# A change to a kernel

A Trainium2 kernel in raw Bass. Each change is traced through the code before it is run; then its result is given, and at the end why.

## The inputs

From the reference program:

~~~python
D_MODEL = 1024
BATCH = 1
SEQ = 512
DEPTH = 2
DEC_BATCH = 8
DEC_SEQ = 8
PAST_LEN = 2048
PAGE_SIZE = 128
HEAD_DIM = 64
MIX_WIDTH = D_MODEL
NSA_HEADS = 8
NSA_KV_HEADS = 2
NSA_GROUP = NSA_HEADS // NSA_KV_HEADS
NSA_WIDTH = NSA_HEADS * HEAD_DIM
KV_W = NSA_KV_HEADS * HEAD_DIM
CONV_CH = MIX_WIDTH - NSA_WIDTH
N_BRANCH = 3
CMP_BLOCK = 32
CMP_STRIDE = 16
CMP_HIDDEN = 128
SEL_BLOCK = 64
N_SELECT = 16
WINDOW = 512
CONV_WIDTH = 31
D_FF = 2816
FFN_CONV_WIDTH = 3
ROPE_THETA = 10000.0
EPS = 1e-6
Q_BLOCK = 128
GATE_COLS = NSA_HEADS * N_BRANCH
IN_COLS = NSA_WIDTH + 6 * KV_W + GATE_COLS + 2 * CONV_CH
kernel_name = "hymba_nsa_conformer_convffn_step"
~~~

The reference program's inputs, by name, type and shape:

~~~text
x_prompt: float32 [1, 512, 1024]
x_sample: float32 [8, 8, 1024]
cache_k_cmp: float32 [2, 160, 128, 2, 64]
cache_v_cmp: float32 [2, 160, 128, 2, 64]
cache_k_slc: float32 [2, 160, 128, 2, 64]
cache_v_slc: float32 [2, 160, 128, 2, 64]
state_k_win: float32 [2, 8, 512, 2, 64]
state_v_win: float32 [2, 8, 512, 2, 64]
state_conv: float32 [2, 8, 30, 512]
state_ffn_conv: float32 [2, 8, 2, 2816]
page_table: int32 [8, 16]
attn_norm: float32 [2, 1024]
w_in: float32 [2, 1024, 2328]
q_norm: float32 [2, 64]
k_norm: float32 [2, 3, 64]
kc_norm: float32 [2, 64]
cmp_pos: float32 [2, 32, 64]
cmp_w1_k: float32 [2, 2048, 128]
cmp_w2_k: float32 [2, 128, 64]
cmp_w1_v: float32 [2, 2048, 128]
cmp_w2_v: float32 [2, 128, 64]
conv_w: float32 [2, 31, 512]
conv_b: float32 [2, 512]
conv_ln_g: float32 [2, 512]
conv_ln_b: float32 [2, 512]
w_out: float32 [2, 1024, 1024]
ffn_norm: float32 [2, 1024]
w_up: float32 [2, 1024, 5632]
ffn_conv_w: float32 [2, 3, 2816]
ffn_conv_b: float32 [2, 2816]
w_down: float32 [2, 2816, 1024]
~~~

## The kernel

This version passes the check below. Parts that the changes do not touch are left out, as marked.

~~~python
from collections import defaultdict
from contextlib import ExitStack
import concourse.bass as bass
import numpy as np
from concourse import mybir
F32 = mybir.dt.float32
BF16 = mybir.dt.bfloat16
I32 = mybir.dt.int32
U32 = mybir.dt.uint32
ALU = mybir.AluOpType
ACT = mybir.ActivationFunctionType
X = mybir.AxisListType.X
ds = bass.ds
P = 128
DM, SEQ, DEPTH, DB, DS, PAST, PAGE = 1024, 512, 2, 8, 8, 2048, 128
HD, NH, NKV, G = 64, 8, 2, 4
CC = 512
DFF = 2816
WIN, CW, FW = 512, 31, 3
NSEL, SELB = 16, 64
CH = 128
EPS = 1e-6
SCALE = HD ** -0.5
NEG = -1e30
NS = DB * DS
NT = SEQ + NS
HN = NT // 2
KD = DM // P
CT = CC // P
FT = DFF // P
QKVC = NH * HD + 6 * NKV * HD + 3 * NH
NCH = 4
CHW = QKVC // NCH
TT = [(0, P), (1, P), (2, P), (3, P), (4, NS)]
NPOOL = DB * (PAST // PAGE) * 5 // 4
CHUNK = 16
NPAIR = CHUNK // 2
NCS = (PAST - 32) // CHUNK + 1
NCP = (SEQ - 32) // CHUNK + 1
NBLK = PAST // SELB
NCAND = NBLK - 2
NPICK = NSEL - 3
XSEG = CW - 1 + DS
XS0 = CW - 1 + SEQ
XW = XS0 + DB * XSEG
FSEG = FW - 1 + DS
FS0 = FW - 1 + SEQ
FWD = FS0 + DB * FSEG
FO_W = FWD - (FW - 1)
KVB = NH * HD
GB0 = KVB + 6 * P
def host_tables():
# ... lines 53 to 80 left out
    lower = np.tile((np.arange(NCAND)[None, :] < np.arange(NCAND)[:, None]).astype(f).reshape(1, -1), (64, 1))
# ... lines 82 to 87 left out
TAIL = XW - XS0
def host_layouts(a):
# ... lines 90 to 101 left out
    def cols(name, n):
        return a[name].reshape(DEPTH, n, P).transpose(0, 2, 1)
# ... lines 104 to 115 left out
    def blocks(name):
        return a[name].reshape(DEPTH, NPOOL, 8, 8, 2, NKV, HD).transpose(0, 1, 4, 6, 2, 3, 5)
    kvc = np.stack([blocks("cache_k_cmp"), blocks("cache_v_cmp")], 5).reshape(DEPTH, NPOOL, P, 256)
    ksT = a["cache_k_slc"].reshape(DEPTH, NPOOL, 8, 16, NKV, HD).transpose(0, 1, 4, 5, 3, 2).reshape(DEPTH, NPOOL, P, P)
    kwT = a["state_k_win"].reshape(DEPTH, DB, P, 4, NKV, HD).transpose(0, 1, 4, 5, 3, 2).reshape(DEPTH, DB, P, WIN)
    return {"x": xT, "w_qkv": qkv.reshape(DEPTH, NCH, P, KD * CHW), "w_glu": glu.reshape(DEPTH, 2 * CT, P, KD * P),
            "w_out": w_out.reshape(DEPTH, KD, P, KD * P), "w_up": w_up.reshape(DEPTH, 2 * FT, P, KD * P),
            "w_down": w_down.reshape(DEPTH, KD, P, FT * P), "w1": w1.reshape(DEPTH, P, 4096), "par": par,
            "hist": hist.reshape(DEPTH, P, CT * TAIL), "kvc": kvc, "ksT": ksT, "kwT": kwT,
            "cache_v_slc": a["cache_v_slc"], "state_k_win": a["state_k_win"], "state_v_win": a["state_v_win"],
            "page_table": a["page_table"]}
def build(nc, I, O):
    ctx = ExitStack()
    with ctx:
        def sb(name, shape, dt=F32):
            return ctx.enter_context(nc.sbuf_tensor(name, shape, dt))
        xT = sb("xT", [P, KD, NT])
        catT = sb("catT", [P, KD, NT])
        XC = sb("XC", [P, CT, XW])
        WR = sb("WR", [P, 4, KD, P])
        rA = sb("rA", [P, KD * NT])
        rB = sb("rB", [P, 2 * FT * P])
        rC = sb("rC", [P, FT * NT])
# ... lines 139 to 143 left out
        seen = sb("seen", [P, 4])
        winm = sb("winm", [64, WIN])
        newm = sb("newm", [64, DS])
        ov = sb("ov", [P, NCAND])
# ... lines 148 to 152 left out
        MS = sb("MS", [P, 5 * 14])
        RS = sb("RS", [P, 5 * 14])
        KM = sb("KM", [P, 4])
        nhalf = sb("nhalf", [P, 14])
        KN = sb("KN", [P, P])
        QB = sb("QB", [P, DB, 64])
        GR = sb("GR", [64, DB * 3])
        st = sb("st", [P, 2 * 16])
        MX = sb("MX", [64, P + 64])
# ... lines 162 to 167 left out
        ps = ctx.enter_context(nc.psum_tensor("ps", [P, 8, 512], F32))
        PV, FP = par[:, PV0:FP0], par[:, FP0:GN0]
        Gn, kcg, w2 = par[:, GN0:KG0], par[:, KG0:W20], par[:, W20:PARW]
        hT = rA[:, :].rearrange("p (k n) -> p k n", k=KD)
        WD = rB[:, :].rearrange("p (s n) -> p s n", s=2)
        Z = rC[:, 0:5 * QKVC].rearrange("p (t c) -> p t c", t=5)
        o = 5 * QKVC
        QT = rC[:, o:o + G * NT].rearrange("p (g n) -> p g n", g=G)
        o += G * NT
        KT = rC[:, o:o + 2 * NT].rearrange("p (b n) -> p b n", b=2)
# ... lines 178 to 181 left out
        CX = [rC[:, o + 254 * i:o + 254 * (i + 1)] for i in range(2)]
        CG = [rC[:, o + 508 + 254 * i:o + 508 + 254 * (i + 1)] for i in range(2)]
        o += 1728
        KcT = [rC[:, o + P * i:o + P * (i + 1)] for i in range(3)]
        Vc = [rC[:, o + P * (3 + i):o + P * (4 + i)] for i in range(3)]
        thl = [rC[:, 4096 + 576 * i:4672 + 576 * i] for i in range(2)]
        DG = rD[:, 0:CW * P]
        kvc = [rD[:, 0:4096], rC[:, 0:4096]]
        actT = rC[:, :].rearrange("p (f n) -> p f n", f=FT)
        lowf = catT[0:64, 0:2, :].rearrange("p k n -> p (k n)")[:, 0:NCAND * NCAND]
        SQ = [rA[:, 896 * i:896 * (i + 1)] for i in range(2)]
        R1, R2 = rA[:, 1792:2688], rA[:, 2688:3584]
        PTX = [rA[:, 3584 + 512 * i:4096 + 512 * i] for i in range(2)]
        PB = [rA[:, 1056 * i:1056 * (i + 1)] for i in range(2)]
        PT = [rA[:, 2112 + 1152 * i:2112 + 1152 * (i + 1)].rearrange("p (k n) -> p k n", k=9) for i in range(2)]
        S = rA[0:64, 0:2704]
        KwT, vwin = rA[:, 2704:3216], rA[:, 3216:3728]
        VN = rA[0:DS, 3728:3984]
        ksT, vsl = rB[:, 0:2048], rB[:, 2048:4096]
        PTS = rB[:, 4096:4096 + 23 * 64].rearrange("p (k n) -> p k n", k=23)
        w1 = [rD[:, 4096 + 2048 * i:6144 + 2048 * i].rearrange("p (j m) -> p j m", j=16) for i in range(2)]
        sq2 = [rD[:, 576 * i:576 * (i + 1)] for i in range(2)]
        nrs = rD[:, 1152:1728]
        gth = [rD[:, 2304 + 576 * i:2880 + 576 * i] for i in range(2)]
        GBf = [rD[:, 594 * i:594 * (i + 1)] for i in range(2)]
        gcf = [rD[:, 1188 + 594 * i:1782 + 594 * i] for i in range(2)]
        thf = [rD[:, 2376 + 594 * i:2970 + 594 * i] for i in range(2)]
        upf = [rD[:, 3564 + 576 * i:4140 + 576 * i] for i in range(2)]
        FS = rD[:, 4716:4716 + FT * 18].rearrange("p (f n) -> p f n", f=FT)
        gates_dram = nc.dram_tensor("gates_scratch", (NS, 24), F32, kind="Internal").ap()
        names = ("x_in0 x_in1 x_in2 x_in3 const_in pages_in const_ok idx_made setup par_in hist_in w1_in uc_out "
                 "wr_in0 wr_in1 wr_in2 wr_in3 wd_in0 wd_in1 unit_made z_made z_kept down_made sq_made sq_summed mu_made "
                 "var_made std_made h_made glu_gate glu_done conv_made diag_made pe_conv_made pe_conv_kept mu_taken "
                 "ln_made ln_tanh conv_done head_sq head_ms head_rs qk_done kv_out gates_out gates_in tr_made tr_kept "
                 "posb_made posb_kept kv_in xt_tr xt_cp hid_made cmp_in cmp_half cmp_th cmp_g cmp_out kn_sq kn_ms kn_rs kn_made "
                 "kct_made kct_kept vct_kept sc_made masked exped p_ready pt_made pt_kept o_made o_kept ks_in vs_in "
                 "win_in pv_done qb_made small_made slc_made win_made cmp_max cmp_exp pc_ready pct_made pct_kept "
                 "imp_made w_masked s_masked s_exped s_ready st_made st_kept s_kept x_upd ff_kept gb_ready gc_done "
                 "fs_saved ff_tanh act_done gb_zero ff_out y_out bulk_out dve_step").split()
        sh = {n: ctx.enter_context(nc.semaphore(n)) for n in names}
        def counter():
            seen_of = defaultdict(int)
            def count(name, k=1):
                seen_of[name] += k
                return sh[name], seen_of[name]
            return seen_of, count
        def halves(ap):
            return ap.rearrange("p (a n) -> p a n", a=2)
        def flat(ap):
            return ap.rearrange("p a n -> p (a n)")
        block = ctx.enter_context(nc.Block())
        @block.sync
        def _(sp):
            seen_of, count = counter()
            def ring(s, src):
                seen_of["unit_made"] += 1
                if seen_of["unit_made"] > 4:
                    sp.wait_ge(sh["unit_made"], seen_of["unit_made"] - 4)
                sp.dma_start(flat(WR[:, s]), src).then_inc(sh[f"wr_in{s}"], 16)
            def qkv(l, ch):
                sp.dma_start(WD[:, ch % 2, 0:KD * CHW], I["w_qkv"][l, ch]).then_inc(sh[f"wd_in{ch % 2}"], 16)
            def pages(b):
                return [sp.value_load(pgs[0:1, b * 16 + g:b * 16 + g + 1], min_val=0, max_val=NPOOL - 1) for g in range(16)]
            def fetch_cmp(l, b):
                for g, page in enumerate(pages(b)):
                    sp.dma_start(kvc[b % 2][:, 256 * g:256 * (g + 1)],
                                 I["kvc"][l, ds(page, 1)].rearrange("a p e -> (a p) e")).then_inc(sh["kv_in"], 16)
            def fetch_keys(l, b):
                for g, page in enumerate(pages(b)):
                    sp.dma_start(ksT[:, P * g:P * (g + 1)],
                                 I["ksT"][l, ds(page, 1)].rearrange("a p e -> (a p) e")).then_inc(sh["ks_in"], 16)
            def down(l, m):
                sp.dma_start(WD[:, m % 2], I["w_down"][l, m]).then_inc(sh[f"wd_in{m % 2}"], 16)
            for i in range(4):
                sp.dma_start(xT[:, 2 * i:2 * i + 2, :], I["x"][:, 2 * i:2 * i + 2, :]).then_inc(sh[f"x_in{i}"], 16)
            sp.dma_start(pgs[:, :], I["page_table"].rearrange("b m -> (b m)").rearrange("(a n) -> a n", a=1)).then_inc(sh["pages_in"], 16)
            for l in range(DEPTH):
                for s in range(4):
                    ring(s, I["w_glu"][l, s])
                if l:
                    sp.wait_ge(*count("down_made", KD))
# ... lines 263 to 267 left out
                for s in range(4):
                    ring(s, I["w_glu"][l, 4 + s])
                for ch in range(2, NCH):
                    sp.wait_ge(*count("z_made", 5))
                    qkv(l, ch)
                sp.wait_ge(*count("z_made", 10))
                sp.wait_ge(*count("glu_done", CT))
                sp.dma_start(O["uc"][l], XC[:, :, SEQ:XW]).then_inc(sh["uc_out"], 16)
                for s in range(4):
                    ring(s, I["w_out"][l, s])
                sp.wait_ge(sh["pages_in"], 16)
                sp.wait_ge(*count("pe_conv_made"))
                fetch_cmp(l, 0)
                fetch_keys(l, 0)
                sp.wait_ge(*count("conv_made", CT - 1))
                sp.wait_ge(*count("uc_out", 16))
                if l + 1 < DEPTH:
                    sp.dma_start(XC[:, :, XS0:XW], I["hist"][l + 1].rearrange("p (c n) -> p c n", c=CT)).then_inc(sh["hist_in"], 16)
                sp.wait_ge(*count("o_kept", 32))
                sp.wait_ge(*count("kv_out", 16 * 12))
                sp.wait_ge(*count("gates_out", 16))
                sp.wait_ge(*count("hid_made", 4))
                fetch_cmp(l, 1)
                for b in range(DB):
                    seen_of["pv_done"] += 1
                    if seen_of["pv_done"] > 1:
                        sp.wait_ge(sh["pv_done"], seen_of["pv_done"] - 1)
                    sp.dma_start(KwT, I["kwT"][l, b]).then_inc(sh["win_in"], 16)
                    sp.dma_start(vwin, I["state_v_win"][l, b].rearrange("(p j) h d -> p (j h d)", j=4)).then_inc(sh["win_in"], 16)
                    sp.dma_start(VN[:, 0:P], O["s_v_slc"][l, b].rearrange("s h d -> s (h d)")).then_inc(sh["win_in"], 16)
                    sp.dma_start(VN[:, P:2 * P], O["s_v_win"][l, b, WIN - DS:WIN].rearrange("s h d -> s (h d)")).then_inc(sh["win_in"], 16)
                    sp.wait_ge(*count("slc_made"))
                    if b + 1 < DB:
                        fetch_keys(l, b + 1)
                        sp.wait_ge(*count("hid_made", 2))
                    if b + 2 < DB:
                        fetch_cmp(l, b + 2)
                sp.wait_ge(sh["pv_done"], seen_of["pv_done"])
                for m in range(2):
                    down(l, m)
                for s in range(4):
                    ring(s, I["w_out"][l, 4 + s])
                for n in range(2 * FT):
                    ring(n % 4, I["w_up"][l, n])
                if l + 1 < DEPTH:
                    sp.wait_ge(*count("act_done", FT))
                    sp.dma_start(par[:, :], I["par"][l + 1]).then_inc(sh["par_in"], 16)
                for m in range(2, KD):
                    sp.wait_ge(sh["down_made"], l * KD + m - 1)
                    down(l, m)
# ... lines 318 to 322 left out
        def _(pool):
            seen_of, count = counter()
            pool.memset(ones[:, :], 1.0).then_inc(sh["const_ok"], 1)
            pool.memset(nhalf[:, :], -0.5).then_inc(sh["const_ok"], 1)
            pool.memset(flat(QB[:, :, :]), 0.0).then_inc(sh["const_ok"], 1)
            pool.memset(XC[:, :, 0:CW - 1], 0.0).then_inc(sh["const_ok"], 1)
            pool.wait_ge(sh["const_ok"], 4)
            pool.wait_ge(sh["idx_made"], 3)
            def gather(dst, src, col, sem):
                off = bass.IndirectOffsetOnAxis(ap=col, axis=0)
                pool.indirect_dma_start(dst, None, src, off).then_inc(sh[sem], 16)
            def chunks(l, b):
                return idx[:, l * DB + b:l * DB + b + 1]
            def gather_values(l, b):
                gather(vsl, I["cache_v_slc"].rearrange("l n (c j) h d -> (l n c) (j h d)", j=CHUNK), chunks(l, b), "vs_in")
            def key_rsqrt(nb):
                pool.wait_ge(*count("kn_ms"))
                pool.tensor_tensor(KM[0:nb, 2:4], KM[0:nb, 0:2], nhalf[0:nb, 0:2], ALU.pow).then_inc(sh["kn_rs"], 1)
            order = ("k_cmp", "v_cmp", "k_slc", "v_slc", "k_win", "v_win")
            def layer(l):
# ... lines 343 to 348 left out
                pool.wait_ge(*count("qk_done", 5))
                for n, name in enumerate(order):
                    pool.dma_start(O["p_" + name][l].rearrange("a (t p) h d -> p (a t) (h d)", p=P),
                                   Z[:, 0:4, KVB + n * P:KVB + (n + 1) * P]).then_inc(sh["kv_out"], 16)
                for n, name in enumerate(order):
                    src = Z[0:NS, 4, KVB + n * P:KVB + (n + 1) * P]
                    dst = O["s_" + name][l] if n < 4 else O["s_" + name][l, :, WIN - DS:WIN]
                    pool.dma_start(dst.rearrange("b s h d -> b s (h d)"), src).then_inc(sh["kv_out"], 16)
                pool.dma_start(gates_dram, Z[0:NS, 4, GB0:GB0 + 24]).then_inc(sh["gates_out"], 16)
# ... lines 358 to 363 left out
                if l == 0:
                    for d, s in (("s_k_win", "state_k_win"), ("s_v_win", "state_v_win")):
                        pool.dma_start(O[d].rearrange("l b w h d -> (l b) (w h d)")[:, 0:(WIN - DS) * P],
                                       I[s].rearrange("l b w h d -> (l b) (w h d)")[:, DS * P:WIN * P]).then_inc(sh["bulk_out"], 16)
                pool.wait_ge(*count("kv_out", 16 * 12))
                for b in range(DB - 1):
                    key_rsqrt(NCS)
                    pool.wait_ge(*count("pv_done"))
                    gather_values(l, b + 1)
                pool.wait_ge(*count("pv_done"))
                pool.wait_ge(*count("h_made", 2 * KD))
                for i in range(2):
# ... lines 376 to 391 left out
        def _(pe):
# ... lines 393 to 395 left out
            def square_sum(k, bank, bufs, n):
                pe.wait_ge(*count("sq_made"))
                for hf in range(2):
                    ins = mm(ps[:, bank + hf, 0:HN], ones[:, :], bufs[k % 2][:, hf * HN:(hf + 1) * HN], start=k == 0, stop=k == n - 1)
                ins.then_inc(sh["sq_summed"], 1)
            def unit(w, rhs, bank, K=KD, each=None):
                for k in range(K):
                    if each:
                        pe.wait_ge(*count(each))
                    for hf in range(2):
                        ins = mm(ps[:, bank + hf, 0:HN], w[:, k * P:(k + 1) * P], rhs[:, k, hf * HN:(hf + 1) * HN],
                                 start=k == 0, stop=k == K - 1)
                return ins
            def ring_unit(n, rhs, bank, each=None):
                pe.wait_ge(*count(f"wr_in{n % 4}", 16))
                return unit(flat(WR[:, n % 4]), rhs, bank, each=each)
            def glu(l):
                for n in range(2 * CT):
                    if n % 2 == 0 and n >= 4:
                        pe.wait_ge(*count("glu_done"))
                    ring_unit(n, hT, 2 * (n % 4), "h_made" if n == 0 else None).then_inc(sh["unit_made"], 1)
                pe.wait_ge(*count("glu_done", 2))
# ... lines 418 to 463 left out
            def second(n, nb, out, pick):
                pe.wait_ge(*count("cmp_g"))
                for h in range(2):
                    ins = mm(out[:, h * HD:(h + 1) * HD], pick(CG[n], h), w2[:, n * HD:(n + 1) * HD], start=True, stop=True)
                ins.then_inc(sh["cmp_out"], 1)
            def prompt_pick(cg, h):
                return cg[:, h * NCP:(h + 1) * NCP]
            def sample_pick(cg, h):
                return cg[:, 0:2 * NCS].rearrange("p (c h) -> p c h", h=2)[:, :, h]
            def keys_T(nb, bank):
                pe.wait_ge(*count("kn_made"))
                tr(ps[:, bank, 384:384 + nb], KN[0:nb, :], ident[0:nb, 0:nb]).then_inc(sh["kct_made"], 1)
            def prompt_compress(l):
# ... lines 477 to 480 left out
                for n in range(2):
                    pe.wait_ge(*count("xt_cp"))
                    xt = PTX[n].rearrange("p (j h r) -> p j h r", j=NPAIR, h=2)
                    for j in range(16):
                        ins = mm(ps[:, 4 + 3 * n, 0:2 * NCP].rearrange("p (h r) -> p h r", h=2), w1[n][:, j, :],
                                 xt[:, j % NPAIR, :, j // NPAIR:j // NPAIR + NCP], start=j == 0, stop=j == 15)
                    ins.then_inc(sh["hid_made"], 1)
                for n in range(2):
                    second(n, NCP, ps[0:NCP, 4 + 3 * n, 256:384], prompt_pick)
# ... lines 490 to 492 left out
            def hidden(b, n):
                src = kvc[b % 2]
                if n == 0:
                    pe.wait_ge(*count("kv_in", 256))
                for j in range(16):
                    o = n * 16 + (j % NPAIR) * 2
                    rhs = src.rearrange("p (c e) -> p c e", e=32)[:, j // NPAIR:j // NPAIR + NCS, o:o + 2]
                    ins = mm(ps[:, 4 + 3 * n, 0:2 * NCS].rearrange("p (c h) -> p c h", h=2), w1[n][:, j, :], rhs,
                             start=j == 0, stop=j == 15)
                ins.then_inc(sh["hid_made"], 1)
            def sample_second(n):
                second(n, NCS, ps[0:NCS, 4 + 3 * n, 256:384], sample_pick)
            def prompt(l):
                def scores(u):
                    g, h, t = u // 8, u // 4 % 2, u % 4
                    if u >= 1:
                        pe.wait_ge(*count("masked"))
                    n = (t + 1) * P
                    hp = slice(HD * h, HD * (h + 1))
                    q = QT[hp, g, t * P:(t + 1) * P]
                    mm(ps[:, u % 2, 0:n], q, KT[hp, 0, 0:n], start=True, stop=True)
                    mm(ps[:, 2 + u % 2, 0:n], q, KT[hp, 1, 0:n], start=True, stop=True)
                    mm(ps[:, 4, 64 * (u % 2):64 * (u % 2) + NCP], q, KcT[2][hp, 0:NCP], start=True, stop=True).then_inc(sh["sc_made"], 1)
                def turn_p(u):
                    t = u % 4
                    pb = PB[u % 2]
                    pe.wait_ge(*count("p_ready"))
                    for e, (o, cnt) in enumerate(((0, t + 1), (512, t + 1), (1024, 1))):
                        seen_of["pt_kept"] += 1
                        if seen_of["pt_kept"] > 2:
                            pe.wait_ge(sh["pt_kept"], seen_of["pt_kept"] - 2)
                        for k in range(cnt):
                            w = P if e < 2 else NCP
                            ins = tr(ps[0:w, 6 + (3 * u + e) % 2, k * P:(k + 1) * P], pb[:, o + k * P:o + k * P + w], ident[:, :])
                        ins.then_inc(sh["pt_made"], 1)
                def weigh(u, base):
                    t = u % 4
                    pt = PT[u % 2]
                    pe.wait_ge(sh["pt_kept"], base + 3 * u + 3)
                    seen_of["o_kept"] += 1
                    if seen_of["o_kept"] > 1:
                        pe.wait_ge(sh["o_kept"], seen_of["o_kept"] - 1)
                    out = ps[:, 5, (u % 2) * P:(u % 2 + 1) * P]
                    for k in range(t + 1):
                        mm(out, Z[:, k, KVB + 3 * P:KVB + 4 * P], pt[:, k, :], start=k == 0, stop=False)
                        mm(out, Z[:, k, KVB + 5 * P:KVB + 6 * P], pt[:, 4 + k, :], start=False, stop=False)
                    mm(out, Vc[2][0:NCP, :], pt[0:NCP, 8, :], start=False, stop=True).then_inc(sh["o_made"], 1)
                base = seen_of["pt_kept"]
                scores(0)
# ... lines 542 to 551 left out
            def decode(l):
                rows = ps[0:64]
                def selected(b, n):
                    return mm(rows[:, n, :].rearrange("p (t g s) -> p t g s", t=4, g=16), QB[:, b, :],
                              ksT.rearrange("p (g t s) -> p t g s", g=16, t=16)[:, 4 * n:4 * n + 4], start=True, stop=True)
                pe.wait_ge(*count("qb_made"))
                for b in range(DB):
                    new = slice(SEQ + b * DS, SEQ + (b + 1) * DS)
                    pe.wait_ge(*count("ks_in", 256))
                    selected(b, 0)
                    selected(b, 1)
                    if b:
                        pe.wait_ge(*count("vct_kept"))
                        pe.wait_ge(*count("kct_kept"))
                    mm(rows[:, 7, 0:DS], QB[:, b, :], KT[:, 0, new], start=True, stop=True)
                    mm(rows[:, 7, DS:2 * DS], QB[:, b, :], KT[:, 1, new], start=True, stop=True)
                    mm(rows[:, 5, 16:16 + NCS], QB[:, b, :], KcT[b % 2][:, 0:NCS], start=True, stop=True).then_inc(sh["small_made"], 1)
                    pe.wait_ge(*count("win_in", 64))
                    mm(rows[:, 6, :], QB[:, b, :], KwT, start=True, stop=True).then_inc(sh["win_made"], 1)
                    selected(b, 2)
                    seen_of["s_kept"] += 1
                    if seen_of["s_kept"] > 1:
                        pe.wait_ge(sh["s_kept"], seen_of["s_kept"] - 1)
                    selected(b, 3).then_inc(sh["slc_made"], 1)
                    pe.wait_ge(*count("pc_ready"))
                    mm(ps[0:NCS, 5, 256:320], S[:, 2576:2576 + NCS], grp[:, :], start=True, stop=True).then_inc(sh["pct_made"], 1)
                    pe.wait_ge(*count("pct_kept"))
                    mm(rows[:, 5, 320:320 + NCAND], PcT[0:NCS, :], ov[0:NCS, :], start=True, stop=True).then_inc(sh["imp_made"], 1)
                    if b + 1 < DB:
                        hidden(b + 1, 0)
                        hidden(b + 1, 1)
# ... lines 583 to 587 left out
                            o, w = ((j * P, P) if j < 16 else (2056 + (j - 16) * P, P) if j < 20
                                    else (2048, DS) if j == 20 else (2568, DS) if j == 21 else (2576, NCS))
                            ins = tr(out[0:w], S[:, o:o + w], ident[0:64, 0:64])
                        ins.then_inc(sh["st_made"], 1)
                    if b + 1 < DB:
                        sample_second(0)
                    pe.wait_ge(*count("st_kept", 3))
                    pe.wait_ge(*count("vs_in", 16))
                    out = ps[:, 3, 0:64]
                    for j in range(16):
                        mm(out, vsl[:, j * P:(j + 1) * P], PTS[:, j, :], start=j == 0, stop=False)
                    for j in range(4):
                        mm(out, vwin[:, j * P:(j + 1) * P], PTS[:, 16 + j, :], start=False, stop=False)
                    for n in range(2):
                        mm(out, VN[:, n * P:(n + 1) * P], PTS[0:DS, 20 + n, :], start=False, stop=False)
                    mm(out, Vc[b % 2][0:NCS, :], PTS[0:NCS, 22, :], start=False, stop=True).then_inc(sh["pv_done"], 1)
                    if b + 1 < DB:
                        sample_second(1)
                        keys_T(NCS, 4)
                pe.wait_ge(sh["s_kept"], seen_of["s_kept"])
                pe.wait_ge(*count("conv_done", 4))
            def mix(l):
                for n in range(KD):
                    if n >= 3:
                        pe.wait_ge(*count("x_upd"))
                    ring_unit(n, catT, 2 * (n % 3)).then_inc(sh["unit_made"], 1)
                    if n:
                        square_sum(n - 1, 6, sq2, KD)
                square_sum(KD - 1, 6, sq2, KD)
                pe.wait_ge(*count("x_upd", 3))
            def expand(l):
                for n in range(2 * FT):
                    if n >= 4:
                        pe.wait_ge(*count("ff_kept"))
                    ring_unit(n, hT, 2 * (n % 4), "h_made" if n == 0 else None).then_inc(sh["unit_made"], 1)
                pe.wait_ge(*count("ff_kept", 4))
                pe.wait_ge(*count("fs_saved", FT))
            def contract(l):
                last = l == DEPTH - 1
                for m in range(KD):
# ... lines 628 to 630 left out
                    if m == 0:
                        for f in range(FT):
                            pe.wait_ge(*count("act_done"))
                            for hf in range(2):
                                ins = mm(ps[:, hf, 0:HN], WD[:, 0, f * P:(f + 1) * P], actT[:, f, hf * HN:(hf + 1) * HN],
                                         start=f == 0, stop=f == FT - 1)
                    else:
# ... lines 638 to 668 left out
        def _(act):
            seen_of, count = counter()
            def copy(out, in_):
                return act.activation(out, in_, ACT.Copy)
            act.dma_start(par[:, :], I["par"][0]).then_inc(sh["par_in"], 16)
            act.dma_start(XC[:, :, XS0:XW], I["hist"][0].rearrange("p (c n) -> p c n", c=CT)).then_inc(sh["hist_in"], 16)
            for dst, name in ((ident, "c_ident"), (rope, "c_rope"), (causal, "c_causal"), (cmpm, "c_cmpm"),
                              (seen, "c_seen"), (winm, "c_winm"), (newm, "c_newm"), (ov, "c_ov"), (sub, "c_sub"), (grp, "c_grp")):
# ... lines 677 to 679 left out
            def square(k, buf, src):
                if k >= 2:
                    act.wait_ge(*count("sq_summed"))
                act.activation(buf[k % 2], src, ACT.Square).then_inc(sh["sq_made"], 1)
            def root(v):
                act.wait_ge(*count("var_made"))
                act.activation(v, v, ACT.Sqrt).then_inc(sh["std_made"], 1)
            def glu(l):
                for c in range(CT):
                    act.wait_ge(*count("unit_made", 2))
                    if c >= 2:
                        act.wait_ge(*count("glu_done"))
                    b0 = 4 * (c % 2) + 2
                    act.activation(halves(gth[c % 2]), ps[:, b0:b0 + 2, 0:HN], ACT.Tanh, scale=0.5).then_inc(sh["glu_gate"], 1)
                act.wait_ge(*count("glu_done", 2))
            def head_squares(t, m):
                if t >= 2:
                    act.wait_ge(*count("qk_done"))
                zt = Z[0:m, t, :]
                act.activation(zt[:, GB0:GB0 + 24], zt[:, GB0:GB0 + 24], ACT.Tanh, scale=0.5)
                act.activation(SQ[t % 2][0:m, 0:512], zt[:, 0:512], ACT.Square)
                act.activation(SQ[t % 2][0:m, 512:896].rearrange("p (j n) -> p j n", j=3),
                               zt[:, KVB:KVB + 6 * P].rearrange("p (j x n) -> p j x n", j=3, x=2)[:, :, 0, :], ACT.Square).then_inc(sh["head_sq"], 1)
            def middle(l):
# ... lines 704 to 716 left out
                act.activation(catT[:, KD - 1, 0:SEQ], ps[:, 0, :], ACT.Identity, bias=PV[:, wcol + CW:wcol + CW + 1])
                act.activation(catT[:, KD - 1, SEQ:NT], ps[:, 1, 0:NS], ACT.Identity, bias=PV[:, wcol + CW:wcol + CW + 1]).then_inc(sh["pe_conv_kept"], 1)
                head_squares(*TT[2])
                for c in range(CT):
# ... lines 721 to 740 left out
            def tanhed(n, nb):
                act.wait_ge(*count("cmp_in"))
                act.activation(CG[n][:, 0:2 * nb], CG[n][:, 0:2 * nb], ACT.Tanh, scale=0.7978845608028654).then_inc(sh["cmp_th"], 1)
            def keys_squared(nb):
                act.wait_ge(*count("cmp_out"))
                act.activation(KN[0:nb, :], ps[0:nb, 4, 256:384], ACT.Square).then_inc(sh["kn_sq"], 1)
            def values_kept(nb, to):
                act.wait_ge(*count("cmp_out"))
                copy(to[0:nb, :], ps[0:nb, 7, 256:384]).then_inc(sh["vct_kept"], 1)
            def keys_kept(nb, to):
                act.wait_ge(*count("kct_made"))
                copy(to[:, 0:nb], ps[:, 4, 384:384 + nb]).then_inc(sh["kct_kept"], 1)
            def compress(nb, to):
                tanhed(0, nb)
                tanhed(1, nb)
                keys_squared(nb)
                values_kept(nb, Vc[to])
                keys_kept(nb, KcT[to])
            def prompt(l):
                def exps(u):
                    t = u % 4
                    act.wait_ge(*count("masked"))
                    c = 16 * (u % 2)
                    for e, (o, w) in enumerate(((1024, NCP), (0, (t + 1) * P), (512, (t + 1) * P))):
                        pb = PB[u % 2][:, o:o + w]
                        ins = act.activation(pb, pb, ACT.Exp, bias=st[:, c + 3 + e:c + 4 + e], scale=SCALE,
                                             accum_out=st[:, c + 6 + e:c + 7 + e])
                    ins.then_inc(sh["exped"], 1)
                def turned_p(u):
                    t = u % 4
                    for e, (o, cnt, w) in enumerate(((0, t + 1, P), (4, t + 1, P), (8, 1, NCP))):
                        act.wait_ge(*count("pt_made"))
                        copy(PT[u % 2][0:w, o:o + cnt, :],
                             ps[0:w, 6 + (3 * u + e) % 2, 0:cnt * P].rearrange("p (k n) -> p k n", n=P)).then_inc(sh["pt_kept"], 1)
                def out_kept(u):
                    g, h, t = u // 8, u // 4 % 2, u % 4
                    act.wait_ge(*count("o_made"))
                    hp = slice(HD * h, HD * (h + 1))
                    copy(catT[hp, g, t * P:(t + 1) * P], ps[hp, 5, (u % 2) * P:(u % 2 + 1) * P]).then_inc(sh["o_kept"], 1)
# ... lines 780 to 795 left out
            def decode(l):
                for b in range(DB):
                    act.wait_ge(*count("cmp_max"))
                    sc = S[:, 2576:2576 + NCS]
                    act.activation(sc, ps[0:64, 5, 16:16 + NCS], ACT.Exp, bias=st[0:64, 1:2], scale=SCALE, accum_out=st[0:64, 2:3]).then_inc(sh["cmp_exp"], 1)
                    act.wait_ge(*count("w_masked"))
                    act.activation(S[:, 2056:2576], S[:, 2056:2576], ACT.Exp, bias=st[0:64, 15:16], scale=SCALE, accum_out=st[0:64, 17:18])
                    act.wait_ge(*count("pct_made"))
                    copy(PcT[0:NCS, :], ps[0:NCS, 5, 256:320]).then_inc(sh["pct_kept"], 1)
                    act.wait_ge(*count("s_masked"))
                    act.activation(S[:, 0:2056], S[:, 0:2056], ACT.Exp, bias=st[0:64, 14:15], scale=SCALE, accum_out=st[0:64, 16:17]).then_inc(sh["s_exped"], 1)
                    if b + 1 < DB:
                        tanhed(0, NCS)
                    for e in range(3):
                        act.wait_ge(*count("st_made"))
                        if e < 2:
                            copy(PTS[:, 8 * e:8 * e + 8, :], ps[:, e, :].rearrange("p (k n) -> p k n", n=64)).then_inc(sh["st_kept"], 1)
                        else:
                            copy(PTS[:, 16:20, :], ps[:, 2, 0:256].rearrange("p (k n) -> p k n", n=64))
                            copy(PTS[0:DS, 20:22, :], ps[0:DS, 2, 256:384].rearrange("p (k n) -> p k n", n=64))
                            copy(PTS[0:NCS, 22, :], ps[0:NCS, 2, 384:448]).then_inc(sh["st_kept"], 1)
                    if b + 1 < DB:
                        tanhed(1, NCS)
                        keys_squared(NCS)
                    act.wait_ge(*count("pv_done"))
                    for h in range(2):
                        hp = slice(HD * h, HD * (h + 1))
# ... lines 823 to 850 left out
            def squares(ready):
                for k in range(KD):
                    ready(k)
                    square(k, sq2, xT[:, k, :])
                act.wait_ge(*count("sq_summed", 2))
                root(nrs)
            def x_loaded(k):
                if k % 2 == 0:
                    act.wait_ge(*count(f"x_in{k // 2}", 16))
            def x_updated(k):
                act.wait_ge(*count("x_upd"))
# ... lines 862 to 874 left out
        def _(dve):
            tt, ts, stt = dve.tensor_tensor, dve.tensor_scalar, dve.scalar_tensor_tensor
            seen_of, count = counter()
            def step(ins):
                ins.then_inc(sh["dve_step"], 1)
                dve.wait_ge(*count("dve_step"))
            def setup():
                dve.wait_ge(sh["const_in"], 16 * 12)
                dve.wait_ge(sh["const_ok"], 4)
                ts(idx[:, 0:DB], pgi[:, :], float(PAGE // CHUNK), sub[:, 0:1], ALU.mult, ALU.add).then_inc(sh["setup"], 1)
                dve.memset(MX[:, P:P + 32], 0.0).then_inc(sh["idx_made"], 1)
                dve.tensor_copy(lower[:, :], lowf).then_inc(sh["idx_made"], 1)
                dve.wait_ge(sh["setup"], 1)
                ts(idx[:, DB:2 * DB], idx[:, 0:DB], float(NPOOL * PAGE // CHUNK), None, ALU.add).then_inc(sh["idx_made"], 1)
            def rstd(bank, width, out):
                ts(halves(out), ps[:, bank:bank + 2, 0:HN], 1.0 / width, EPS, ALU.mult, ALU.add).then_inc(sh["var_made"], 1)
                dve.wait_ge(*count("std_made"))
                step(dve.reciprocal(out, out))
            def norm(which):
                dve.wait_ge(*count("sq_summed", KD))
                rstd(6, DM, nrs)
                for k in range(KD):
                    stt(hT[:, k, :], xT[:, k, :], PV[:, 8 * which + k:8 * which + k + 1], nrs, ALU.mult, ALU.mult).then_inc(sh["h_made"], 1)
# ... lines 898 to 928 left out
            def head_means(t):
                m = TT[t][1]
                dve.wait_ge(*count("head_sq"))
                ms = MS[0:m, 14 * t:14 * t + 14]
                step(dve.tensor_reduce(ms, SQ[t % 2][0:m, :].rearrange("p (h d) -> p h d", h=14), X, ALU.add))
                ts(ms, ms, 1.0 / HD, EPS, ALU.mult, ALU.add).then_inc(sh["head_ms"], 1)
# ... lines 935 to 989 left out
            def gelu_in(n, nb):
                dve.wait_ge(*count("hid_made"))
                x, g = CX[n][:, 0:2 * nb], CG[n][:, 0:2 * nb]
                step(ts(x, ps[:, 4 + 3 * n, 0:2 * nb], posb[:, n:n + 1], None, ALU.add))
                step(stt(g, x, 0.044715, x, ALU.mult, ALU.mult))
                stt(g, g, 1.0, x, ALU.add, ALU.mult).then_inc(sh["cmp_in"], 1)
                dve.wait_ge(*count("cmp_in"))
                ts(x, x, 0.5, None, ALU.mult).then_inc(sh["cmp_half"], 1)
            def gelu_out(n, nb):
                x, g = CX[n][:, 0:2 * nb], CG[n][:, 0:2 * nb]
                dve.wait_ge(*count("cmp_half"))
                dve.wait_ge(*count("cmp_th"))
                stt(g, g, 1.0, x, ALU.add, ALU.mult).then_inc(sh["cmp_g"], 1)
            def key_norm(nb):
                dve.wait_ge(*count("kn_sq"))
                kn = KN[0:nb, :].rearrange("p (h d) -> p h d", h=2)
                step(dve.tensor_reduce(KM[0:nb, 0:2], kn, X, ALU.add))
                ts(KM[0:nb, 0:2], KM[0:nb, 0:2], 1.0 / HD, EPS, ALU.mult, ALU.add).then_inc(sh["kn_ms"], 1)
                dve.wait_ge(*count("kn_rs"))
                step(tt(kn, ps[0:nb, 4, 256:384].rearrange("p (h d) -> p h d", h=2), KM[0:nb, 2:4].unsqueeze(2).to_broadcast([nb, 2, HD]), ALU.mult))
                tt(kn, kn, kcg[0:nb, :].unsqueeze(1).to_broadcast([nb, 2, HD]), ALU.mult).then_inc(sh["kn_made"], 1)
            def compress(nb):
                gelu_in(0, nb)
                gelu_out(0, nb)
                gelu_in(1, nb)
                gelu_out(1, nb)
                key_norm(nb)
# ... lines 1017 to 1031 left out
                def weight(u):
                    g, h, t, c, pb = u // 8, u // 4 % 2, u % 4, 16 * (u % 2), PB[u % 2]
                    dve.wait_ge(*count("exped"))
                    r = st[:, c + 6:c + 9]
                    step(ts(r, r, 1e-30, None, ALU.max))
                    step(dve.reciprocal(r, r))
                    step(tt(r, r, Z[:, t, GB0 + 12 * h + 3 * g:GB0 + 12 * h + 3 * g + 3], ALU.mult))
                    n = (t + 1) * P
                    for e, (o, w) in enumerate(((1024, NCP), (0, n), (512, n))):
                        ins = ts(pb[:, o:o + w], pb[:, o:o + w], st[:, c + 6 + e:c + 7 + e], None, ALU.mult)
                    ins.then_inc(sh["p_ready"], 1)
# ... lines 1043 to 1053 left out
            def decode(l):
# ... lines 1055 to 1059 left out
                for h in range(2):
                    hp = slice(HD * h, HD * (h + 1))
                    for g in range(G):
                        ins = dve.tensor_copy(QB[hp, :, 32 * h + 8 * g:32 * h + 8 * g + 8],
                                              QT[hp, g, SEQ:NT].rearrange("p (b i) -> p b i", b=DB))
                ins.then_inc(sh["qb_made"], 1)
                dve.wait_ge(*count("gates_in", 128))
                for b in range(DB):
                    dve.wait_ge(*count("small_made"))
                    step(dve.tensor_reduce(s[:, 0:1], ps[0:64, 5, 16:16 + NCS], X, ALU.max))
                    ts(s[:, 1:2], s[:, 0:1], -SCALE, None, ALU.mult).then_inc(sh["cmp_max"], 1)
                    dve.wait_ge(*count("win_made"))
                    for o, w, src, m, c in ((2048, DS, ps[0:64, 7, 0:DS], newm, 8), (2056, WIN, ps[0:64, 6, :], winm, 9),
                                            (2568, DS, ps[0:64, 7, DS:2 * DS], newm, 10)):
# ... lines 1074 to 1076 left out
                    ts(s[:, 15:16], s[:, 13:14], -SCALE, None, ALU.mult).then_inc(sh["w_masked"], 1)
                    dve.wait_ge(*count("cmp_exp"))
                    step(ts(s[:, 3:4], s[:, 2:3], 1e-30, None, ALU.max))
                    step(dve.reciprocal(s[:, 3:4], s[:, 3:4]))
                    ts(sc, sc, s[:, 3:4], None, ALU.mult).then_inc(sh["pc_ready"], 1)
                    dve.wait_ge(*count("imp_made"))
                    step(dve.tensor_copy(impv[:, 0:NCAND], ps[0:64, 5, 320:320 + NCAND]))
# ... lines 1084 to 1094 left out
                    step(dve.tensor_copy(MX[:, 0:P].rearrange("p (n e) -> p n e", e=4), MX[:, P:P + 32].unsqueeze(2).to_broadcast([64, 32, 4])))
                    dve.wait_ge(*count("slc_made"))
                    for n in range(4):
                        ins = dve.tensor_tensor_reduce(S[:, n * 512:(n + 1) * 512].rearrange("p (j n) -> p j n", j=4),
# ... lines 1099 to 1118 left out
            def mix(l):
                dve.wait_ge(*count("unit_made", 2 * CT))
                for n in range(KD):
                    dve.wait_ge(*count("unit_made"))
                    xm = halves(xT[:, n, :])
                    b0 = 2 * (n % 3)
                    tt(xm, xm, ps[:, b0:b0 + 2, 0:HN], ALU.add).then_inc(sh["x_upd"], 1)
# ... lines 1126 to 1143 left out
            def contract(l):
                for m in range(KD):
                    dve.wait_ge(*count("down_made"))
                    xm = halves(xT[:, m, :])
                    b0 = 2 * (m % 2)
                    tt(xm, xm, ps[:, b0:b0 + 2, 0:HN], ALU.add).then_inc(sh["x_upd"], 1)
# ... lines 1150 to 1165 left out
PK, SK, SW = (DEPTH, 1, SEQ, NKV, HD), (DEPTH, DB, DS, NKV, HD), (DEPTH, DB, WIN, NKV, HD)
OUTS = [("y", (P, KD, NT)), ("p_k_cmp", PK), ("p_v_cmp", PK), ("p_k_slc", PK),
# ... lines 1168 to 1170 left out
def kernel(**inputs):
# ... lines 1172 to 1174 left out
    arrays, I, O = {}, {}, {}
    laid = host_layouts({n: np.asarray(a) for n, a in inputs.items()})
    laid["chunk_pages"] = np.repeat(laid["page_table"], PAGE // CHUNK, 1).T
    for name, a in list(host_tables().items()) + list(laid.items()):
        a = np.ascontiguousarray(a)
        arrays["in_" + name] = a
        I[name] = nc.dram_tensor("in_" + name, a.shape, mybir.dt.from_np(a.dtype), kind="ExternalInput").ap()
    for name, shape in OUTS:
        O[name] = nc.dram_tensor("out_" + name, shape, F32, kind="ExternalOutput").ap()
# ... lines 1184 to 1196 left out
~~~

## The check

Each version is built for the chip and then run in the instruction-level simulator with its race detector on. The run must end, and the outputs must be finite and agree with the reference within bounds. A version can fail by a data race, a semaphore race, a deadlock, NaN or inf, wrong values, a read of memory that it has not written, or a refusal by the build. The simulator fills memory that was never written with NaN and refuses most reads of bytes that still belong to an earlier tile. The race detector takes semaphore waits and drains, with what follows from them, as order. Queue order serves between TensorE's matmuls and transposes, except in the row-tile case below; on another engine it does not order a compute instruction's write after an earlier compute instruction's read, whatever the distance. It also counts as data races, when nothing orders them, two engines on one PSUM bank and 32-partition quadrant, reads included; two matmuls from different row tiles of one tiling mode into one bank and quadrant; and two Pool instructions in which different Q7 cores both read or both write the same 16 partitions, the cores being counted from each operand's start partition. A wait on an engine's compute instruction covers its earlier compute instructions. Most reads of SBUF or PSUM bytes last written under another tensor's name are refused, padding included.

## Change 1, to the kernel above

~~~diff
--- before.py
+++ after.py
@@ -195,8 +195,9 @@
         PB = [rA[:, 1056 * i:1056 * (i + 1)] for i in range(2)]
         PT = [rA[:, 2112 + 1152 * i:2112 + 1152 * (i + 1)].rearrange("p (k n) -> p k n", k=9) for i in range(2)]
         S = rA[0:64, 0:2704]
-        KwT, vwin = rA[:, 2704:3216], rA[:, 3216:3728]
-        VN = rA[0:DS, 3728:3984]
+        KwT = [rA[:, 2704:3216], XC[:, 0, CW - 1:XS0]]
+        vwin = [rA[:, 3216:3728], XC[:, 1, CW - 1:XS0]]
+        VN = [rA[0:DS, 3728:3984], XC[0:DS, 2, CW - 1:CW - 1 + 2 * P]]
         ksT, vsl = rB[:, 0:2048], rB[:, 2048:4096]
         PTS = rB[:, 4096:4096 + 23 * 64].rearrange("p (k n) -> p k n", k=23)
         w1 = [rD[:, 4096 + 2048 * i:6144 + 2048 * i].rearrange("p (j m) -> p j m", j=16) for i in range(2)]
@@ -242,12 +243,18 @@
                 sp.dma_start(WD[:, ch % 2, 0:KD * CHW], I["w_qkv"][l, ch]).then_inc(sh[f"wd_in{ch % 2}"], 16)
             def pages(b):
                 return [sp.value_load(pgs[0:1, b * 16 + g:b * 16 + g + 1], min_val=0, max_val=NPOOL - 1) for g in range(16)]
-            def fetch_cmp(l, b):
-                for g, page in enumerate(pages(b)):
+            def fetch_cmp(l, b, at):
+                for g, page in enumerate(at):
                     sp.dma_start(kvc[b % 2][:, 256 * g:256 * (g + 1)],
                                  I["kvc"][l, ds(page, 1)].rearrange("a p e -> (a p) e")).then_inc(sh["kv_in"], 16)
-            def fetch_keys(l, b):
-                for g, page in enumerate(pages(b)):
+            def fetch_window(l, b):
+                q = b % 2
+                sp.dma_start(KwT[q], I["kwT"][l, b]).then_inc(sh["win_in"], 16)
+                sp.dma_start(vwin[q], I["state_v_win"][l, b].rearrange("(p j) h d -> p (j h d)", j=4)).then_inc(sh["win_in"], 16)
+                sp.dma_start(VN[q][:, 0:P], O["s_v_slc"][l, b].rearrange("s h d -> s (h d)")).then_inc(sh["win_in"], 16)
+                sp.dma_start(VN[q][:, P:2 * P], O["s_v_win"][l, b, WIN - DS:WIN].rearrange("s h d -> s (h d)")).then_inc(sh["win_in"], 16)
+            def fetch_keys(l, b, at):
+                for g, page in enumerate(at):
                     sp.dma_start(ksT[:, P * g:P * (g + 1)],
                                  I["ksT"][l, ds(page, 1)].rearrange("a p e -> (a p) e")).then_inc(sh["ks_in"], 16)
             def down(l, m):
@@ -277,8 +284,9 @@
                     ring(s, I["w_out"][l, s])
                 sp.wait_ge(sh["pages_in"], 16)
                 sp.wait_ge(*count("pe_conv_made"))
-                fetch_cmp(l, 0)
-                fetch_keys(l, 0)
+                first = pages(0)
+                fetch_cmp(l, 0, first)
+                fetch_keys(l, 0, first)
                 sp.wait_ge(*count("conv_made", CT - 1))
                 sp.wait_ge(*count("uc_out", 16))
                 if l + 1 < DEPTH:
@@ -287,22 +295,23 @@
                 sp.wait_ge(*count("kv_out", 16 * 12))
                 sp.wait_ge(*count("gates_out", 16))
                 sp.wait_ge(*count("hid_made", 4))
-                fetch_cmp(l, 1)
+                fetch_window(l, 0)
+                later = pages(1)
+                fetch_cmp(l, 1, later)
                 for b in range(DB):
-                    seen_of["pv_done"] += 1
-                    if seen_of["pv_done"] > 1:
-                        sp.wait_ge(sh["pv_done"], seen_of["pv_done"] - 1)
-                    sp.dma_start(KwT, I["kwT"][l, b]).then_inc(sh["win_in"], 16)
-                    sp.dma_start(vwin, I["state_v_win"][l, b].rearrange("(p j) h d -> p (j h d)", j=4)).then_inc(sh["win_in"], 16)
-                    sp.dma_start(VN[:, 0:P], O["s_v_slc"][l, b].rearrange("s h d -> s (h d)")).then_inc(sh["win_in"], 16)
-                    sp.dma_start(VN[:, P:2 * P], O["s_v_win"][l, b, WIN - DS:WIN].rearrange("s h d -> s (h d)")).then_inc(sh["win_in"], 16)
-                    sp.wait_ge(*count("slc_made"))
+                    if b:
+                        sp.wait_ge(*count("pv_done"))
                     if b + 1 < DB:
-                        fetch_keys(l, b + 1)
+                        fetch_window(l, b + 1)
+                        sp.wait_ge(*count("slc_made"))
+                        fetch_keys(l, b + 1, later)
+                    if b + 2 < DB:
+                        later = pages(b + 2)
                         sp.wait_ge(*count("hid_made", 2))
-                    if b + 2 < DB:
-                        fetch_cmp(l, b + 2)
-                sp.wait_ge(sh["pv_done"], seen_of["pv_done"])
+                        fetch_cmp(l, b + 2, later)
+                sp.wait_ge(*count("slc_made"))
+                sp.wait_ge(*count("hid_made", 2))
+                sp.wait_ge(*count("pv_done"))
                 for m in range(2):
                     down(l, m)
                 for s in range(4):
@@ -567,7 +576,7 @@
                     mm(rows[:, 7, DS:2 * DS], QB[:, b, :], KT[:, 1, new], start=True, stop=True)
                     mm(rows[:, 5, 16:16 + NCS], QB[:, b, :], KcT[b % 2][:, 0:NCS], start=True, stop=True).then_inc(sh["small_made"], 1)
                     pe.wait_ge(*count("win_in", 64))
-                    mm(rows[:, 6, :], QB[:, b, :], KwT, start=True, stop=True).then_inc(sh["win_made"], 1)
+                    mm(rows[:, 6, :], QB[:, b, :], KwT[b % 2], start=True, stop=True).then_inc(sh["win_made"], 1)
                     selected(b, 2)
                     seen_of["s_kept"] += 1
                     if seen_of["s_kept"] > 1:
@@ -597,9 +606,9 @@
                     for j in range(16):
                         mm(out, vsl[:, j * P:(j + 1) * P], PTS[:, j, :], start=j == 0, stop=False)
                     for j in range(4):
-                        mm(out, vwin[:, j * P:(j + 1) * P], PTS[:, 16 + j, :], start=False, stop=False)
+                        mm(out, vwin[b % 2][:, j * P:(j + 1) * P], PTS[:, 16 + j, :], start=False, stop=False)
                     for n in range(2):
-                        mm(out, VN[:, n * P:(n + 1) * P], PTS[0:DS, 20 + n, :], start=False, stop=False)
+                        mm(out, VN[b % 2][:, n * P:(n + 1) * P], PTS[0:DS, 20 + n, :], start=False, stop=False)
                     mm(out, Vc[b % 2][0:NCS, :], PTS[0:NCS, 22, :], start=False, stop=True).then_inc(sh["pv_done"], 1)
                     if b + 1 < DB:
                         sample_second(1)
~~~

### Trace

1. The hunks, in the order of the diff.
   - Views: `KwT`, `vwin` and `VN` become two-entry lists. Entry 0 is the old rA range. Entry 1 lies in `XC` channel tiles 0, 1 and 2, from column `CW - 1`.
   - `fetch_cmp` and `fetch_keys` take page values as an argument. The new `fetch_window(l, b)` issues the four window DMAs into slot `b % 2`, each adding 16 to `win_in`.
   - Before the loop: `first = pages(0)` serves both first fetches.
   - Sync's decode loop: `fetch_window(l, 0)` and `later = pages(1)` precede it. Inside, the waits on `pv_done`, `slc_made` and `hid_made` are rearranged, and the window for b+1 is fetched at trip b.
   - PE `decode`: the three operands are indexed by `b % 2`. The wait `pe.wait_ge(*count("win_in", 64))` is unchanged.

2. Shapes of the new views. CW - 1 = 30 and XS0 = 30 + 512 = 542, so `XC[:, 0, CW - 1:XS0]` is 128 by 512, the size of rA 2704:3216. `vwin[1]` is the same size. `VN[1]` is partitions 0:8, columns 30:286, which is 256 wide like rA 3728:3984. All are F32 SBUF starting at partition 0, legal as matmul operands and DMA destinations. CT = 4, so tiles 0, 1 and 2 exist. No new tensor is allocated.

3. Could the XC bytes still be in use when window 1 arrives? Before the loop Sync waits `sp.wait_ge(*count("pe_conv_made"))`, `sp.wait_ge(*count("conv_made", CT - 1))` and `sp.wait_ge(*count("uc_out", 16))`. The uc DMA reads columns 512:, overlapping 512:542 of the new slots, and its wait covers that. The hist DMA writes columns from 542, which are disjoint. The bodies of `convolve` and `middle` are partly left out, so the last reader of tiles 0 to 2 is judged by these named waits alone: three `conv_made` for the tiles not on PE, one `pe_conv_made`. The printed lines show no later use of XC in the layer.

4. Does slot 1 outlive its use into the next layer? Sync waits for the last `pv_done` before the down and ring fetches, and glu of layer 1 follows PE's own decode. The zero padding at columns 0:30 is not touched, because the slots start at 30. That closes it.

5. Page values, by hand. `first` is pages(0), used for compression 0 and keys 0. Then `later = pages(1)` feeds `fetch_cmp(l, 1, later)`. Trip 0: `fetch_keys(l, 1, later)` uses pages(1), then `later = pages(2)` and `fetch_cmp(l, 2, later)`. Trip 3 uses pages(4) for keys, then loads pages(5). Trip 6 fetches keys 7 with pages(7), loaded at trip 5. Each index is right, and 16 values are live at a time, as in the old calls.

6. Counts per layer. `pv_done`: trips 1 to 7 take seven, the closing wait one, total 8, matching eight increments. `slc_made`: trips 0 to 6 take seven, the closing wait one, total 8. `hid_made`: 4 before the loop, 2 at trips 0 to 5 (12), 2 at the close, total 18; PE makes 2 for the prompt plus 16 for samples 0 to 7. The counters agree across layers.

7. Can the new order deadlock? At trip b Sync waits for `pv_done` of b-1 before `slc_made` of b. PE at sample b needs window b, fetched at trip b-1 or before the loop, and keys b, also fetched at trip b-1. Trip 7 waits `pv_done` 7, and PE reaches that with everything fetched by trip 6. No cycle appears.

8. Overwriting of slots. At trip 1 Sync waits `pv_done` 1, then fetches window 2 into slot 0; PE finished with slot 0 at sample 0's last matmul, which carries `pv_done`. At trip 2 the wait for `pv_done` 2 frees slot 1. The bytes themselves are guarded against early overwriting.

9. How many window fetches are in flight on `win_in`? Layer 0: `fetch_window(l, 0)` issues four DMAs, +64 in total. Next come value loads and `fetch_cmp(l, 1, later)`. At trip 0, `if b:` is false, so `fetch_window(l, b + 1)` issues four more DMAs onto the same semaphore, +64. Between them Sync waits on nothing, neither `win_in` nor any PE event that follows a wait on it.

10. What does PE's first wait prove? At b = 0 it is `win_in >= 64`, with up to 128 increments possible from eight DMAs. Window 1's engine completions can supply some of the 64 while one of window 0's DMAs is unfinished. For example, 48 from three DMAs of window 0 and 16 from window 1's `KwT[1]` give 64 with `VN[0]` or even `KwT[0]` not landed. Could the common Sync queue order them? The Trainium skill's DMA page says completion is not FIFO per issuing engine, and that two DMAs in flight sharing one semaphore let a wait pass before the earlier one has fully landed; it asks for one semaphore per in-flight slot. HWDGE may also post the unused engines' share at once: the `VN` fetches span 8 partitions, so k is at most 8 and at least half their count may be posted early.

11. Did the old loop have this exposure? Before, window b+1 was issued only after `pv_done` of b, and that matmul follows PE's `win_in` wait for b. At most one group of 64 was in flight, so its wait needed every increment. The removed order was what made the single semaphore exact.

12. Middle trips. At trip 3 Sync waits `pv_done` 3 (samples 0 to 2 done) and issues window 4. Window 3 was issued at trip 2 and PE's wait for 256 at sample 3 need not have passed. Windows 3 and 4 can both be in flight, so the ambiguity recurs. At trip 7 nothing new is issued.

13. Other semaphores in the moved code. `ks_in`: keys b+1 are issued after `slc_made` of b, which follows PE's `ks_in` wait for b. `kv_in`: compression b+2 is issued after `hid_made` for b+1, which follows the `kv_in` wait for b+1; before the loop, `hid_made` 4 covers sample 0's wait. Both stay one group at a time. Slots of WR use separate `wr_in0` to `wr_in3`, so those stay exact too.

14. Weighing. Shapes, page indices, counts and byte reuse hold. The fault is the shared `win_in`, met first at layer 0, sample 0. It is present on every schedule, since no wait orders window 1's increments after PE's wait for 64. The unordered read of `KwT[0]` is the consequence of that same ambiguous wait, so a data race report is the second possibility. The forecast is a semaphore race on `win_in`.

Verdict before the run: it fails with a semaphore race (chance of passing: 5 in 100).

### Result

The version failed with a semaphore race.

~~~text
SemaphoreRace: SP (I-628) increments semaphore 176:win_in from 64 to 80 and is not ordered after PE (I-7544)'s wait for it >= 64, which can be met by SP (I-400) (incremented it to 16), SP (I-401) (incremented it to 32), SP (I-402) (incremented it to 48), SP (I-403) (incremented it to 64) and also by SP (I-401) (incremented it to 32), SP (I-402) (incremented it to 48), SP (I-403) (incremented it to 64) and this update: on hardware the wait may pass after either.
~~~

## Trying a fix

Steps 9, 10 and 14 found this fault. I-400 to I-403 are window 0's four DMAs, I-628 is window 1's first, and I-7544 is PE's wait for 64. A repair must give each slot its own semaphore; a wait before the fetch would undo the prefetch.

~~~diff
--- before.py
+++ after.py
@@ -217,5 +217,5 @@
                  "posb_made posb_kept kv_in xt_tr xt_cp hid_made cmp_in cmp_half cmp_th cmp_g cmp_out kn_sq kn_ms kn_rs kn_made "
                  "kct_made kct_kept vct_kept sc_made masked exped p_ready pt_made pt_kept o_made o_kept ks_in vs_in "
-                 "win_in pv_done qb_made small_made slc_made win_made cmp_max cmp_exp pc_ready pct_made pct_kept "
+                 "win_in0 win_in1 pv_done qb_made small_made slc_made win_made cmp_max cmp_exp pc_ready pct_made pct_kept "
                  "imp_made w_masked s_masked s_exped s_ready st_made st_kept s_kept x_upd ff_kept gb_ready gc_done "
                  "fs_saved ff_tanh act_done gb_zero ff_out y_out bulk_out dve_step").split()
@@ -250,8 +250,8 @@
             def fetch_window(l, b):
                 q = b % 2
-                sp.dma_start(KwT[q], I["kwT"][l, b]).then_inc(sh["win_in"], 16)
-                sp.dma_start(vwin[q], I["state_v_win"][l, b].rearrange("(p j) h d -> p (j h d)", j=4)).then_inc(sh["win_in"], 16)
-                sp.dma_start(VN[q][:, 0:P], O["s_v_slc"][l, b].rearrange("s h d -> s (h d)")).then_inc(sh["win_in"], 16)
-                sp.dma_start(VN[q][:, P:2 * P], O["s_v_win"][l, b, WIN - DS:WIN].rearrange("s h d -> s (h d)")).then_inc(sh["win_in"], 16)
+                sp.dma_start(KwT[q], I["kwT"][l, b]).then_inc(sh[f"win_in{q}"], 16)
+                sp.dma_start(vwin[q], I["state_v_win"][l, b].rearrange("(p j) h d -> p (j h d)", j=4)).then_inc(sh[f"win_in{q}"], 16)
+                sp.dma_start(VN[q][:, 0:P], O["s_v_slc"][l, b].rearrange("s h d -> s (h d)")).then_inc(sh[f"win_in{q}"], 16)
+                sp.dma_start(VN[q][:, P:2 * P], O["s_v_win"][l, b, WIN - DS:WIN].rearrange("s h d -> s (h d)")).then_inc(sh[f"win_in{q}"], 16)
             def fetch_keys(l, b, at):
                 for g, page in enumerate(at):
@@ -576,5 +576,5 @@
                     mm(rows[:, 7, DS:2 * DS], QB[:, b, :], KT[:, 1, new], start=True, stop=True)
                     mm(rows[:, 5, 16:16 + NCS], QB[:, b, :], KcT[b % 2][:, 0:NCS], start=True, stop=True).then_inc(sh["small_made"], 1)
-                    pe.wait_ge(*count("win_in", 64))
+                    pe.wait_ge(*count(f"win_in{b % 2}", 64))
                     mm(rows[:, 6, :], QB[:, b, :], KwT[b % 2], start=True, stop=True).then_inc(sh["win_made"], 1)
                     selected(b, 2)
~~~

Each semaphore now has one group of 64 in flight: window b+2 is issued only after `pv_done` of b, which follows PE's wait for window b. Each slot gains 256 per layer, on both sides, so the counts agree in layer 1. One semaphore more is needed; the message's index 176 leaves room likely. The remaining risk is a left-out reader of XC or of `win_in`, or a race that the first report hid. A pass is expected. Chance of passing: 90 in 100.

The patched version passed the check.

The run confirms that the patch cures the fault; it was not run on a chip. It gives up one more semaphore and no overlap. The cause goes too far in "must give each slot its own semaphore; a wait before the fetch would undo the prefetch": a Sync wait for the current window's full `win_in` count would also order the increments and still allow a fetch before `pv_done`. The forecast's guess at left-out readers met no report.

## Why change 1 failed

An increment that a wait did not count, and that could stand in for one it counted, is safe only when ordered after the wait or after the increments it counted. Before the change, `pv_done` gave that order. A chip would be exposed too: the Trainium skill's DMA page says completion is not FIFO per issuing engine, reports stale data when two in-flight DMAs share a semaphore, and asks for one per in-flight slot. The chip harm is not run.

The trace in hindsight. The trace's forecast was right. Step 9 decided it, step 10 gave the same kind of mix as the message, and step 11 named the lost `pv_done` order correctly. The recounts hold: `hid_made` 4 + 12 + 2 = 18, `pv_done` 8, and 256 at sample 3. Step 3 rests on the left-out readers of `XC`, and step 13 on the left-out call of `hidden` for sample 0. The patched version keeps the XC slots, the page order and the moved waits, and the check raised nothing against those.

To carry over. When a load is moved earlier so that two slots' DMAs can be in flight, check that the consumer's wait cannot be met by the later slot's increments; one semaphore per in-flight slot keeps the wait exact.
